# A change to a kernel

A Trainium2 kernel in raw Bass. Each change is traced through the code before it is run; then its result is given, and at the end why.

## The inputs

From the reference program:

~~~python
D_MODEL = 1024
BATCH = 1
SEQ = 2048
DEPTH = 1
MEM_LEN = 256
SB_HEADS = 4
SB_HEAD_DIM = 128
SB_WIDTH = SB_HEADS * SB_HEAD_DIM
Q_BLOCK = 128
POOL_WINDOWS = (2, 4, 8, 16)
POOL_GROUPS = 4
POOL_GROUP_DIM = 128
POOL_WIDTH = POOL_GROUPS * POOL_GROUP_DIM
LRU_BLOCKS = 8
LRU_BLOCK_DIM = 64
LRU_WIDTH = LRU_BLOCKS * LRU_BLOCK_DIM
CONV_WIDTH = 4
LRU_C = 8.0
XA_HEADS = 4
XA_HEAD_DIM = 128
XA_WIDTH = XA_HEADS * XA_HEAD_DIM
N_BRANCH = 4
BRANCH_WIDTH = 512
DN_ALPHA = (2 * DEPTH) ** 0.25
DN_BETA = (8 * DEPTH) ** -0.25
LN_EPS = 1e-5
SPLIT_SIZES = (SB_WIDTH, SB_WIDTH, SB_WIDTH, SB_WIDTH, POOL_WIDTH, POOL_WIDTH, LRU_WIDTH, LRU_WIDTH, XA_WIDTH, XA_WIDTH, N_BRANCH * D_MODEL)
IN_WIDTH = 10 * 512 + N_BRANCH * D_MODEL
kernel_name = 'hybrid_stickbreak_pool_rglru_memxattn'
_drawn_inputs = setup_inputs
def setup_inputs(seed: int = 0) -> dict:
    key = jax.random.key(seed)
    ks = jax.random.split(key, 20)
    f32 = jnp.float32
    nrm = lambda k, shape, fan_in, mult=1.0: jax.random.normal(k, shape, f32) * (fan_in ** -0.5) * mult
    x = jax.random.normal(ks[0], (BATCH, SEQ, D_MODEL), f32)
    mem = jax.random.normal(ks[1], (BATCH, MEM_LEN, D_MODEL), f32)
    w_in = nrm(ks[2], (DEPTH, D_MODEL, IN_WIDTH), D_MODEL)
    w_pool = nrm(ks[3], (DEPTH, POOL_GROUPS, POOL_GROUP_DIM, POOL_GROUP_DIM), POOL_GROUP_DIM)
    pool_scale = 1.0 + 0.02 * jax.random.normal(ks[4], (DEPTH, POOL_WIDTH), f32)
    conv_w = nrm(ks[5], (DEPTH, CONV_WIDTH, LRU_WIDTH), CONV_WIDTH)
    conv_b = 0.01 * jax.random.normal(ks[6], (DEPTH, LRU_WIDTH), f32)
    w_rg = nrm(ks[7], (DEPTH, LRU_BLOCKS, LRU_BLOCK_DIM, LRU_BLOCK_DIM), LRU_BLOCK_DIM)
    b_rg = 0.01 * jax.random.normal(ks[8], (DEPTH, LRU_WIDTH), f32)
    w_ig = nrm(ks[9], (DEPTH, LRU_BLOCKS, LRU_BLOCK_DIM, LRU_BLOCK_DIM), LRU_BLOCK_DIM)
    b_ig = 0.01 * jax.random.normal(ks[10], (DEPTH, LRU_WIDTH), f32)
    a_c = jax.random.uniform(ks[11], (DEPTH, LRU_WIDTH), f32, minval=0.9, maxval=0.999)
    sig = a_c ** (1.0 / LRU_C)
    lru_L = jnp.log(sig) - jnp.log1p(-sig)
    w_mem_kv = nrm(ks[12], (DEPTH, D_MODEL, 2 * XA_WIDTH), D_MODEL)
    w_branch = nrm(ks[13], (DEPTH, N_BRANCH, BRANCH_WIDTH, D_MODEL), BRANCH_WIDTH, DN_BETA)
    w_out = nrm(ks[14], (DEPTH, D_MODEL, D_MODEL), D_MODEL, DN_BETA)
    ln_g = 1.0 + 0.02 * jax.random.normal(ks[15], (DEPTH, D_MODEL), f32)
    ln_b = 0.02 * jax.random.normal(ks[16], (DEPTH, D_MODEL), f32)
    return {'x': x, 'mem': mem, 'w_in': w_in, 'w_pool': w_pool, 'pool_scale': pool_scale,
            'conv_w': conv_w, 'conv_b': conv_b, 'w_rg': w_rg, 'b_rg': b_rg, 'w_ig': w_ig, 'b_ig': b_ig,
            'lru_L': lru_L, 'w_mem_kv': w_mem_kv, 'w_branch': w_branch, 'w_out': w_out,
            'ln_g': ln_g, 'ln_b': ln_b}
def setup_inputs(seed=0):
    import zlib
    import numpy as np
    out = dict(_drawn_inputs(seed))
    spreads = {}
    factors = {'mem': 6.048,
     'pool_scale': 200.0,
     'conv_b': 200.0,
     'b_rg': 200.0,
     'b_ig': 200.0,
     'w_mem_kv': 5.701,
     'ln_g': 23.431,
     'ln_b': 23.421,
     'conv_w': 25.984,
     'w_rg': 64.0,
     'w_ig': 37.592,
     'lru_L': 44.536}
    for name, (base, spread) in spreads.items():
        noise = np.random.default_rng([zlib.crc32(name.encode()), seed]).standard_normal(out[name].shape)
        drawn = base * np.exp(spread * noise) if base else spread * noise
        out[name] = __import__('jax').numpy.asarray(drawn.astype(out[name].dtype))
    for name, factor in factors.items():
        out[name] = (out[name] * factor).astype(out[name].dtype)
    return out
~~~

## The kernel

This version passes the check below. Parts that the changes do not touch are left out, as marked.

~~~python
from contextlib import ExitStack
import concourse.bass as bass
from concourse import mybir
F32 = mybir.dt.float32
F32R = mybir.dt.float32r
ALU = mybir.AluOpType
ACT = mybir.ActivationFunctionType
AX_X = mybir.AxisListType.X
P = 128
SEQ = 2048
D = 1024
MEM = 256
HALVES = 2
T = SEQ // HALVES
C = 512
NC = T // C
KD = D // P
HEADS = 4
KB = HEADS
NB = 4
FT = D // P
# ... lines 22 to 55 left out
def wait_if(engine, semaphore, count):
    if count > 0:
        engine.wait_ge(semaphore, count)
# ... lines 59 to 75 left out
    g0 = half * PAIRS
# ... lines 77 to 88 left out
def build(nc, xt, xrow, memt, w8, w4, wgate, wpool, prm, cst, ln_g, ln_b, out):
    with ExitStack() as ctx:
        base = (nc.sbuf_base + 31) // 32 * 32
        KIB = 1024
        def at(name, kib, shape, dt=F32):
            return nc.alloc_sbuf_tensor_at(name, [P] + shape, dt, offset=base + int(kib * KIB))
        def sem(name):
            return ctx.enter_context(nc.semaphore(name))
        XBH = [at(f"XBH{b}", 8 * PLACE[b], [2, C], F32R) for b in range(NU)]
        XBL = [at(f"XBL{b}", 8 * PLACE[b] + 4, [2, C], F32R) for b in range(NU)]
# ... lines 99 to 103 left out
        R = 148
        RC = R + 71.25
# ... lines 106 to 116 left out
        PRM = at("PRM", RC + 2.25, [KB, P_ALL])
# ... lines 118 to 120 left out
        SM = at("SM", RC + 2.78125, [32])
# ... lines 122 to 138 left out
        GT = [ST[1], ST[2], ST[0], at("GT3", R + 28, [T])]
        YH = [at(f"YH{h}", R + k, [T], F32R) for h, k in enumerate((40, 44, 32, 36))]
        MB = [at(f"MB{i}", R + 60.25 + 4 * i, [T]) for i in range(2)]
        PS = [at(f"PS{i}", R + 32 + 4.0625 * i, [HALO + T]) for i in range(2)]
        PLH = at("PLH", R + 40.125, [T], F32R)
        PLL = at("PLL", R + 44.125, [T], F32R)
# ... lines 145 to 147 left out
        WPH = at("WPH", R + 2, [HEADS, P], F32R)
        WPL = at("WPL", R + 28, [HEADS, P], F32R)
        LI = [at(f"LI{i}", R + k, [T]) for i, k in enumerate((0, 32))]
        LR = [at(f"LR{i}", R + k, [T]) for i, k in enumerate((28, 52.03125))]
        XC = [at(f"XC{i}", R + 32 + 4 * i, [T]) for i in range(2)]
        XCH = at("XCH", R + 40, [T], F32R)
        XCL = at("XCL", R + 44, [T], F32R)
        LU = at("LU", R + 48, [4 + T])
        LG = [at(f"LG{i}", R + 52.03125 + 4 * i, [T]) for i in range(2)]
        LA, LT = at("LA", R + 60.03125, [T]), at("LT", R + 64.03125, [T])
        WGR = at("WGR", R + 68.25, [2, P])
        WGH = at("WGH", R + 69.25, [2, P], F32R)
# ... lines 160 to 171 stand in the diff
        ML = [at(f"ML{i}", 104 + 4 * i, [KD, P], F32R) for i in range(2)]
        LNG = at("LNG", R + 28, [D])
        LNB = at("LNB", R + 16, [D])
        RES = [at(f"RES{i}", R + k, [D]) for i, k in enumerate((20, 64.25, 24))]
        OR = [at(f"OR{i}", k, [KD, P]) for i, k in enumerate((112, 116, 120, 134, 124, 138, 128, 142))]
        XRAW = [at(f"XRAW{j}", R + 32 + 8 * j, [2, T]) for j in range(KD // 2)]
        CRAW = at("CRAW", 96, [C_ALL])
# ... lines 179 to 192 stand in the diff
        Z0, Z1, JX, ACC, OB = bank("Z0"), bank("Z1"), bank("JX"), bank("ACC"), bank("OB")
        ZB = [Z0, Z1, JX]
        BR = [[Z0, Z1], [ACC, OB]]
        KBANK = [ACC, OB, JX, J[2]]
        ROWS = J + [JX, Z0, Z1, ACC, OB]
        w_raw, w_hi, s_raw = [sem(f"w_raw{i}") for i in range(2)], sem("w_hi"), sem("s_raw")
        a_lo, s_lo, t_lo = sem("a_lo"), sem("s_lo"), sem("t_lo")
        pr_done, cp_done, ad_done = sem("pr_done"), sem("cp_done"), sem("ad_done")
        x_in, t_raw, x_hi, x_lo = [sem(f"x_in{i}") for i in range(KD // 2)], sem("t_raw"), sem("x_hi"), sem("x_lo")
        big_raw = [sem(f"big_raw{k}") for k in range(FT)]
        c_in, c_made, exp_l, small = sem("c_in"), sem("c_made"), sem("exp_l"), sem("small")
        m_in = [sem(f"m_in{i}") for i in range(2)]
        mk_hi, mk_kept = sem("mk_hi"), sem("mk_kept")
        mk_done, mk_free, mv_done, mv_free = sem("mk_done"), sem("mk_free"), sem("mv_done"), sem("mv_free")
        q_kept, k_kept, v_kept, y_kept = sem("q_kept"), sem("k_kept"), sem("v_kept"), sem("y_kept")
        k_hi, k_lo, q_in, q_hi, q_lo = sem("k_hi"), sem("k_lo"), sem("q_in"), sem("q_hi"), sem("q_lo")
        k_in, v_in = [sem(f"k_in{i}") for i in range(NK)], [sem(f"v_in{i}") for i in range(NV)]
        y_back = sem("y_back")
        v_tr, v_blk, never_made = sem("v_tr"), sem("v_blk"), sem("never_made")
        z_done, abs_done, exp_done, ln_done = sem("z_done"), sem("abs_done"), sem("exp_done"), sem("ln_done")
        p_done, p_masked, p_hi, p_lo = sem("p_done"), sem("p_masked"), sem("p_hi"), sem("p_lo")
        m_done, m_masked, acc_done = sem("m_done"), sem("m_masked"), sem("acc_done")
        arg_done, w_done, pv_done = sem("arg_done"), sem("w_done"), sem("pv_done")
        sig, sil, y_f, y_hi, y_lo = sem("sig"), sem("sil"), sem("y_f"), sem("y_hi"), sem("y_lo")
        b_raw, b_hi, b_lo = [sem(f"b_raw{i}") for i in range(2)], sem("b_hi"), sem("b_lo")
        branch_done, gate_sig, mu_done, merged = sem("branch_done"), sem("gate_sig"), sem("mu_done"), sem("merged")
        m_kept, mb_in, m_back = [sem(f"m_kept{i}") for i in range(2)], [sem(f"mb_in{i}") for i in range(2)], sem("m_back")
        pw_in, pw_hi, pw_lo = sem("pw_in"), sem("pw_hi"), sem("pw_lo")
        pl_f, pl_hi, pl_lo, mix_done = sem("pl_f"), sem("pl_hi"), sem("pl_lo"), sem("mix_done")
        gw_in, gw_hi, gw_lo = sem("gw_in"), sem("gw_hi"), sem("gw_lo")
        xc_act, xc_f, xc_lo = sem("xc_act"), sem("xc_f"), sem("xc_lo")
# ... lines 224 to 230 stand in the diff
        mt_hi, mt_lod, mt_lop = sem("mt_hi"), sem("mt_lod"), sem("mt_lop")
        row_done, row_free, stat_done = sem("row_done"), sem("row_free"), sem("stat_done")
        xr_in, ln_in, var_done, std_done = [sem(f"xr_in{i}") for i in range(3)], sem("ln_in"), sem("var_done"), sem("std_done")
        inv_done, scaled, o_ready, o_rest = sem("inv_done"), sem("scaled"), sem("o_ready"), sem("o_rest")
        o_out = [sem(f"o_out{i}") for i in range(3)]
# ... lines 236 to 239 left out
        def y_count(half, n, h=KB):
            return half * NB * KB * NC + (n * KB + h) * NC
        def f_count(half, n, f=FT):
            return (half * NB + n) * FT + f
        def add_count(half, n, f=FT):
            return (half * (NB - 1) + n - 1) * FT + f
        def wait_kept(engine, half, n, f):
            engine.wait_ge(m_kept[f % 2], 16 * (half * 14 + n * 4 + f // 2 + 1))
# ... lines 248 to 270 left out
        def _(sp):
# ... lines 272 to 327 left out
            def pair(g, after={}):
                for i in range(PIECES):
                    piece(g, i)
                    if i in after:
                        after[i]()
# ... lines 333 to 352 left out
            def load_merged(half, n, f):
                if f < 2:
                    wait_kept(sp, half, n - 1, f + 6)
                elif n == NB - 1 and f - 2 >= KEPT:
                    sp.wait_ge(merged, add_count(half, n, f - 1))
# ... lines 358 to 360 left out
            def keep_merged(half, n, f):
                if n:
                    sp.wait_ge(merged, add_count(half, n, f + 1))
# ... lines 364 to 379 left out
            def load_memory_keys(half, h):
                if h:
                    sp.wait_ge(sc_done, 4 * (half * HEADS + h))
                else:
                    sp.wait_ge(gates_done, 2 * HEADS * (half + 1))
                for i in range(2):
                    sp.dma_start(KM[i][:].bitcast(F32), km_keep[i, :, h * MEM:(h + 1) * MEM]).then_inc(km_back, 16)
            def load_memory_values(half, h):
                if h:
# ... lines 389 to 395 stand in the diff
                    if n == 2:
                        sp.wait_ge(y_f, y_count(half, 2))
                    elif n == 3:
                        sp.wait_ge(xo_done, NC * HEADS * (half + 1))
# ... lines 400 to 410 left out
                else:
                    def first_weights():
# ... lines 413 to 416 left out
                        else:
                            sp.wait_ge(sc_done, 4 * HEADS * (half + 1))
                        load_b(half, n, 0)
                    pair(g0, {8: first_weights})
                pair(g0 + 1, {7: first_sums, 9: lambda: load_b(half, n, 1)})
# ... lines 422 to 428 stand in the diff
                    exchange(half, n, 6)
# ... lines 430 to 463 left out
                load_x(0, j)
# ... lines 465 to 475 stand in the diff
                if r == HALVES * TB - 1:
                    sp.wait_ge(o_rest, 1)
# ... lines 478 to 490 stand in the diff
                        load_k(half, first_step(half, 0) + s)
# ... lines 492 to 494 left out
                merge(half, 0)
# ... lines 496 to 502 stand in the diff
                sp.wait_ge(branch_done, f_count(half, NB - 1))
# ... lines 504 to 509 left out
                sp.wait_ge(merged, add_count(half, NB - 1))
# ... lines 511 to 530 left out
        def _(pe):
            def pass3(to, w, x, first):
                (wh, wl), (xh, xl) = w, x
                nc.tensor.matmul(to, wh, xh, start=first, stop=True, skip_group_check=True)
                nc.tensor.matmul(to, wh, xl, start=False, stop=True, skip_group_check=True)
                return nc.tensor.matmul(to, wl, xh, start=False, stop=True, skip_group_check=True)
            def block_product(to, w, w0, b, first):
                for k in range(2):
                    mm = pass3(to[:], (w[0][:, w0 + k, :], w[1][:, w0 + k, :]), (XBH[b][:, k, :], XBL[b][:, k, :]),
# ... lines 540 to 542 left out
            def piece(g, i):
# ... lines 544 to 574 left out
                mm = block_product(to, w, w0 + i % 2 * 2, i, i in (0, 2, 4, 12))
# ... lines 576 to 579 left out
            def turn(g, part):
# ... lines 581 to 586 left out
                for j in range(4):
                    mm = nc.tensor.transpose(c[:, j * P:(j + 1) * P], v[:, (4 * part + j) * P:(4 * part + j + 1) * P],
                                             IDENT[:])
                mm.then_inc(v_tr, 1)
            def pair(g, inside={}):
                for i in range(PIECES):
                    if i in inside:
                        inside[i]()
                    piece(g, i)
            for h in range(HEADS):
                pe.wait_ge(big_raw[h], 16)
                for k in range(KD):
                    if h == 0 and k % (KD // 2) == 0:
                        pe.wait_ge(m_in[2 * k // KD], 16)
                    mm = nc.tensor.matmul(KBANK[h][:, 0:MEM], MW[:, h, k, :], MRAW[:, k, :], start=k == 0,
                                          stop=k == KD - 1)
                mm.then_inc(mk_done, 1)
            def memory_all_values():
                for k in range(HEADS, MEM_TILES):
                    pe.wait_ge(big_raw[k], 16)
                for m in range(MEM // P):
                    to = BR[0][m][:].rearrange("p (h d) -> p h d", h=HEADS)
                    for k in range(KD):
                        mm = nc.tensor.matmul(to, MRAW[:, k, m * P:(m + 1) * P], MW[:, HEADS:, k, :], start=k == 0,
# ... lines 611 to 668 left out
            def branch(half, n, i):
                for p in range(2):
# ... lines 671 to 675 left out
                    for k in range(KB):
                        for m, (w, y) in enumerate(((BH, YH), (BH, YL), (BL, YH))):
                            for c in range(NC):
                                mm = nc.tensor.matmul(BR[p][c][:], w[p][:, k, :], y[k][:, c * C:(c + 1) * C],
                                                      start=(k == 0 and m == 0), stop=(k == KB - 1 and m == 2))
                    mm.then_inc(branch_done, 1)
            def merge(half, n, inside={}):
                g0 = half * PAIRS + (M0, M1, M2, M3)[n]
                if n:
                    pair(g0, inside)
                for i in range(1, 4):
                    pair(g0 + i)
                    branch(half, n, i - 1)
                branch(half, n, 3)
            def mixing(half, h):
# ... lines 691 to 694 left out
                for c in range(NC):
                    s = slice(c * C, (c + 1) * C)
                    mm = pass3([Z0, Z1][c][:], (WPH[:, h, :], WPL[:, h, :]), (PLH[:, s], PLL[:, s]), True)
                mm.then_inc(mix_done, 1)
            def gates(half, h):
# ... lines 700 to 705 left out
                for r in range(2):
                    for c in range(NC):
                        s = slice(c * C, (c + 1) * C)
                        mm = pass3(BR[r][c][:], (WGH[:, r, :], WGL[:, r, :]), (XCH[:, s], XCL[:, s]), True)
                    mm.then_inc(gates_done, 1)
            def memory_scores(half, h):
# ... lines 712 to 716 left out
                wait_if(pe, pt_done, 4 * hh)
                for c in range(NC):
                    if c:
                        wait_if(pe, y_f, y_count(half, 3, h))
                    for t in range(C // P):
                        q = slice(c * C + t * P, c * C + (t + 1) * P)
                        to = BR[c][t // 2][:, (t % 2) * MEM:(t % 2 + 1) * MEM]
                        mm = pass3(to, (XQH[:, q], XQL[:, q]), (KM[0][:], KM[1][:]), True)
                        if t % 2:
                            mm.then_inc(sc_done, 1)
            def memory_turned(half, h):
                hh = half * HEADS + h
                for c in range(NC):
                    pe.wait_ge(nm_done, 4 * (NC * hh + c + 1))
                    for m in range(MEM // P):
                        for t in range(C // P):
                            mm = nc.tensor.transpose(BR[c][m][:, t * P:(t + 1) * P], PR[c][:, t, m * P:(m + 1) * P],
                                                     IDENT[:])
                        mm.then_inc(tr_done, 1)
# ... lines 736 to 746 stand in the diff
                pair(g0, {} if half else {4: memory_all_values})
                pair(g0 + 1)
                for h in range(HEADS):
                    attention(half, h)
                merge(half, 0)
                for h in range(HEADS):
                    pair(g0 + POOL0 + h, {8: lambda: mixing(half, h - 1)} if h else {})
                merge(half, 1, {8: lambda: mixing(half, HEADS - 1)})
                for h in range(HEADS):
                    pair(g0 + LRU0 + h, {5: lambda: gates(half, h - 1)} if h else {})
                merge(half, 2, {5: lambda: gates(half, HEADS - 1)})
                for h in range(HEADS):
                    pair(g0 + XA0 + h, {9: lambda: memory_turned(half, h - 1),
                                        12: lambda: memory_values(half, h - 1)} if h else {})
                    memory_scores(half, h)
                merge(half, 3, {9: lambda: memory_turned(half, HEADS - 1), 12: lambda: memory_values(half, HEADS - 1)})
                def part_of(t, part, ks):
                    to = ROWS[(2 * t + part) % 8]
                    for k in ks:
                        mm = pass3(to[:], (MH[t % 2][:, k, :], ML[t % 2][:, k, :]), (WO[part][0][:, k, :],
# ... lines 767 to 798 left out
        def _(act):
# ... lines 800 to 814 left out
            def second_tile(g):
                act.wait_ge(w_raw[1], 16 * (g + 1))
                wait_if(act, pr_done, PRODUCTS * g)
                nc.scalar.copy(WH2[:], RAW[1][:, 4:8, :]).then_inc(w_hi, 1)
            def gates_read(half, n, f):
                if n:
                    act.wait_ge(merged, add_count(half, n, f) + 1)
                else:
                    act.wait_ge(mu_done, f_count(half, n, f) + 1)
            def room(g, p):
# ... lines 825 to 836 left out
                elif kind == "merge" and i >= 2:
                    gates_read(half, n, 2 * i + p - 4)
                elif kind == "merge" and n == 0:
# ... lines 840 to 843 left out
                        act.wait_ge(sil, half * NB * KB + HEADS)
                    elif p:
# ... lines 846 to 851 stand in the diff
                        act.wait_ge(y_f, y_count(half, 2, HEADS - 1))
                elif kind == "pool":
# ... lines 854 to 868 left out
                elif p == 0:
                    act.wait_ge(sc_done, 4 * (half * HEADS + i))
                elif i > 1:
                    act.wait_ge(sil, (half * NB + 3) * KB + i - 1)
            def shared(g, p, c, bank, made):
                act.wait_ge(pr_done, PRODUCTS * g + made)
                nc.scalar.copy(dest(g)[p][:, c * C:(c + 1) * C], J[(g + bank) % 2][:]).then_inc(cp_done, 1)
# ... lines 876 to 906 left out
            def pair(g, after={}):
                for i in range(PIECES):
                    piece(g, i)
                    if i in after:
                        after[i]()
# ... lines 912 to 946 left out
            for dst, col, n in ((IDENT, C_ID, P), (SUFFIX, C_SUF, P), (CARRY, C_CAR, P), (DIAG, C_DIAG, P)):
                nc.scalar.copy(dst[:], CRAW[:, col:col + n]).then_inc(c_made, 1)
            nc.scalar.copy(COUNT[:].rearrange("p a b -> p (a b)"), CRAW[:, C_CNT:C_ALL]).then_inc(c_made, 1)
# ... lines 950 to 973 left out
            def load_queries(half, h):
                act.wait_ge(q_kept, 16 * (half * HEADS + h + 1))
# ... lines 976 to 982 stand in the diff
            def split_queries(half, h):
# ... lines 984 to 1036 left out
            def merge(half, n, after={}):
                g0 = half * PAIRS + (M0, M1, M2, M3)[n]
                if n:
                    pair(g0, after)
                if n % 2 == 0:
                    table(SET_EXP_TANH)
                gate(g0, 0)
                if n == 2:
                    hooks = {3: lambda: (gate(g0, 1), split_y(half, n, (2, 3))),
                             7: lambda: (split_b(half, n, 0), split_b(half, n, 1))}
                else:
                    split_b(half, n, 0)
                    split_b(half, n, 1)
                    hooks = {3: lambda: (gate(g0, 1), split_y(half, n))}
                hooks[11] = lambda: gate(g0 + 1, 0)
                pair(g0 + 1, hooks)
                for i in range(2, 4):
                    gate(g0 + i - 1, 1)
                    split_b(half, n, 2 * i - 2)
                    split_b(half, n, 2 * i - 1)
                    pair(g0 + i, {11: lambda: gate(g0 + i, 0)})
                gate(g0 + 3, 1)
                if n == NB - 1:
                    for k in range(4):
                        split_out(half, k)
                split_b(half, n, 6)
                if n == NB - 1:
                    for k in range(4, 7):
                        split_out(half, k)
                split_b(half, n, 7)
                if n == NB - 1:
                    split_out(half, 7)
# ... lines 1069 to 1133 left out
            def memory_queries(half, h):
                act.wait_ge(ad_done, 4 * (half * PAIRS + XA0 + h) + 2)
                wait_if(act, sc_done, 4 * (half * HEADS + h))
                nc.scalar.mul(XQH[:], XQR[:], SCALE).then_inc(xq_hi, 1)
            def memory_weights(half, h):
                hh = half * HEADS + h
                wait_if(act, tr_done, 4 * hh)
                for c in range(NC):
                    act.wait_ge(mx_done, 2 * (NC * hh + c) + 2)
                    for t in range(C // P):
                        k = 16 * c + t
# ... lines 1145 to 1150 stand in the diff
                g0 = half * PAIRS
                if half:
# ... lines 1153 to 1155 left out
                              3: lambda: [unit_hi(half, u) for u in (12, 13)]})
                else:
# ... lines 1158 to 1165 stand in the diff
                        nc.scalar.activation(SM[:, KB:2 * KB], SM[:, 0:KB], ACT.Exp, scale=-1.0).then_inc(exp_l, 1)
                    pair(g0, {1: lambda: [unit_hi(half, u) for u in (10, 11, 6, 7)],
# ... lines 1168 to 1173 left out
                merge(half, 0)
# ... lines 1175 to 1177 left out
                merge(half, 1, {1: lambda: (pooled(half, HEADS - 1), pool_silu(half, HEADS - 1))})
                for h in range(HEADS):
                    hooks = {8: lambda: split_gate_weights(half, h), 9: lambda: first_tap(half, h),
                             11: lambda: convolved(half, h)}
                    if h:
                        hooks[5] = lambda: gate_values(half, h - 1)
                        hooks[11] = lambda: (decays(half, h - 1), convolved(half, h), root(half, h - 1))
                    pair(g0 + LRU0 + h, hooks)
                merge(half, 2, {5: lambda: gate_values(half, HEADS - 1), 9: lambda: decays(half, HEADS - 1),
                                12: lambda: (split_y(half, 2, (0, 1)), root(half, HEADS - 1))})
                for h in range(HEADS):
                    hooks = {9: lambda: memory_queries(half, h)}
# ... lines 1190 to 1197 stand in the diff
                    if t == 1:
                        act.wait_ge(wo_dve, half * 6 + 5)
                    if t >= 2:
                        act.wait_ge(row_done, 2 * (half * TB + t - 1))
                    nc.scalar.copy(MH[t % 2][:, ks, :], MERGED[:, ks, t * P:(t + 1) * P]).then_inc(mt_hi, 1)
# ... lines 1203 to 1236 left out
        def _(dve):
            chain = [0]
            def link(ins):
                chain[0] += 1
                ins.then_inc(small, 1)
                dve.wait_ge(small, chain[0])
            V_ = nc.vector
            def unit_lo(half, u):
                raw, hi, lo = unit(u)
                dve.wait_ge(x_hi, NU * half + HI_ORDER[half].index(u) + 1)
                if u not in PLAIN:
                    dve.wait_ge(t_raw, 8 * half + SUM_ORDER[half].index(u - T2 + T4 if u in (T2, T2 + 1) else u) + 1)
                    if u in (T3, T3 + 1):
                        dve.wait_ge(t_raw, 8 * half + SUM_ORDER[half].index(u - T3 + T2) + 1)
                V_.tensor_tensor(lo, raw, hi.bitcast(F32), ALU.subtract).then_inc(x_lo, 1)
# ... lines 1252 to 1322 left out
            def pair(g, after={}):
                for i in range(PIECES):
                    piece(g, i)
                    if i in after:
                        after[i]()
# ... lines 1328 to 1439 left out
            def gated(half, n, f):
# ... lines 1441 to 1444 left out
                for c in range(NC):
                    s = slice(c * C, (c + 1) * C)
                    to = GT[f % 4][:, s] if n else MB[f % 2][:, s]
                    mm = V_.scalar_tensor_tensor(to, GT[f % 4][:, s], 1.0, BR[f % 2][c][:], ALU.add, ALU.mult)
# ... lines 1449 to 1461 left out
            def merge(half, n, after={}):
                g0 = half * PAIRS + (M0, M1, M2, M3)[n]
                if n:
                    pair(g0, after)
                hooks = {5: lambda: rest_y(half, n)}
                if n == 2:
                    hooks = {1: lambda: recur(half, HEADS - 1), 5: lambda: rest_y(half, n, (2, 3))}
                pair(g0 + 1, hooks)
                for i in range(2, 4):
                    for f in (2 * i - 4, 2 * i - 3):
                        gated(half, n, f)
                        add(half, n, f)
                    pair(g0 + i)
                if n < NB - 1:
                    for f in range(4, 8):
                        gated(half, n, f)
                        add(half, n, f)
                    return
                rest_out(half, 0)
                rest_out(half, 2)
                gated(half, n, 4)
                rest_out(half, 4)
                gated(half, n, 5)
                rest_out(half, 5)
                rest_out(half, 6)
                gated(half, n, 6)
                add(half, n, 6)
                rest_rows(half, 0, slice(0, 6), 1)
                rest_out(half, 7)
                gated(half, n, 7)
                add(half, n, 7)
# ... lines 1493 to 1527 left out
            def convolve(half, h):
                xc = XC[h % 2]
                dve.wait_ge(xc_act, 4 * (half * HEADS + h) + 3)
                for j in range(1, TAPS):
                    mm = V_.scalar_tensor_tensor(xc[:], LU[:, 1 + j:1 + j + T], PRM[:, h, j:j + 1], xc[:], ALU.mult,
# ... lines 1533 to 1541 left out
            def convolved(half, h):
                dve.wait_ge(xc_act, 4 * (half * HEADS + h) + 4)
                V_.tensor_tensor(XCL[:], XC[h % 2][:], XCH[:].bitcast(F32), ALU.subtract).then_inc(xc_lo, 1)
            def recur(half, h):
# ... lines 1546 to 1550 left out
                link(V_.scalar_tensor_tensor(r, LI[h // 3][:], 1.0, r, ALU.add, ALU.mult))
                link(V_.scalar_tensor_tensor(r, r, 0.5 * ROOT_DOWN, XC[h % 2][:], ALU.mult, ALU.mult))
                link(V_.tensor_copy(SM2[:, 0:1], HSTATE[:, h:h + 1]))
                link(V_.tensor_tensor_scan(LT[:], LA[:], r, SM2[:, 0:1], ALU.mult, ALU.add))
                link(V_.tensor_copy(HSTATE[:, h:h + 1], LT[:, T - 1:T]))
                dve.wait_ge(sil, (half * NB + 2) * KB + h + 1)
                for c in range(NC):
                    s = slice(c * C, (c + 1) * C)
                    V_.tensor_tensor(Y[h][:, s], LT[:, s], Y[h][:, s], ALU.mult).then_inc(y_f, 1)
            def memory_max(half, h):
                hh = half * HEADS + h
                wait_if(dve, ex_done, 4 * NC * hh)
                for c in range(NC):
                    m = 16 * c + 4
                    for i in range(2):
                        dve.wait_ge(sc_done, 2 * (NC * hh + c) + i + 1)
                        V_.reduce_max(SM[:, m + 2 * i:m + 2 * i + 2], BR[c][i][:].rearrange("p (t m) -> p t m", t=2),
                                      AX_X, negate=True).then_inc(mx_done, 1)
            def memory_norm(half, h):
                hh = half * HEADS + h
# ... lines 1571 to 1578 stand in the diff
            def memory_queries(half, h):
                dve.wait_ge(xq_hi, half * HEADS + h + 1)
                V_.scalar_tensor_tensor(XQL[:], XQR[:], SCALE, XQH[:].bitcast(F32), ALU.mult, ALU.subtract
                                        ).then_inc(xq_lo, 1)
            def memory_turned(half, h):
                hh = half * HEADS + h
# ... lines 1585 to 1594 stand in the diff
                    dve.wait_ge(xo_done, NC * hh + c + 1)
                    dve.wait_ge(sil, (half * NB + 3) * KB + h + 1)
                    y = Y[h][:, c * C:(c + 1) * C]
                    V_.tensor_tensor(y, BR[1][c][:], y, ALU.mult).then_inc(y_f, 1)
            def rest_rows(half, t, ks, count):
# ... lines 1600 to 1602 left out
                V_.tensor_tensor(ML[t][:, ks, :], MERGED[:, ks, t * P:(t + 1) * P], MH[t][:, ks, :].bitcast(F32),
                                 ALU.subtract).then_inc(mt_lod, 1)
# ... lines 1605 to 1621 left out
            def normed(half, t):
# ... lines 1623 to 1625 left out
                V_.reciprocal(ln[:, L_INV:L_INV + 1], ln[:, L_STD:L_STD + 1]).then_inc(inv_done, 1)
# ... lines 1627 to 1629 left out
            for half in range(HALVES):
                g0 = half * PAIRS
                if half:
                    for u in SUM_ORDER[half][4:]:
                        x_sum(half, u)
                    unit_lo(half, 6)
                    unit_lo(half, 7)
                    pair(g0, {1: lambda: [unit_lo(half, u) for u in (8, 9)],
                              5: lambda: [unit_lo(half, u) for u in (10, 11, 12, 13)]})
# ... lines 1639 to 1642 left out
                    pair(g0 + 1, {1: lambda: last_rows(TB - 2), 6: lambda: last_rows(TB - 1)})
                else:
# ... lines 1645 to 1654 stand in the diff
                    attention(half, h)
                output(half, HEADS - 1, 1)
                if half == 0:
                    decay_rates()
                merge(half, 0)
                for h in range(HEADS):
                    hooks = {9: lambda: windows(half, h, (0, 1)), 11: lambda: windows(half, h, (2, 3)),
                             13: lambda: differences(half, h)}
                    if h:
                        hooks[4] = lambda: silu(half, 1, h - 1, PG[(h - 1) % 2][:])
                        hooks[8] = lambda: mixed(half, h - 1)
                    pair(g0 + POOL0 + h, hooks)
                merge(half, 1, {4: lambda: silu(half, 1, HEADS - 1, PG[(HEADS - 1) % 2][:]),
                                8: lambda: mixed(half, HEADS - 1)})
                for h in range(HEADS):
                    hooks = {9: lambda: convolve(half, h), 13: lambda: convolved(half, h)}
                    if h:
                        hooks[11] = lambda: (silu(half, 2, h - 1, LG[(h - 1) % 2][:]), variance(half, h - 1))
# ... lines 1673 to 1683 left out
                for h in range(HEADS):
                    hooks = hooks_of(h - 1) if h else {}
# ... lines 1686 to 1713 left out
        def _(pool):
# ... lines 1715 to 1751 left out
            def pair(g, after={}):
                for i in range(PIECES):
                    piece(g, i)
                    if i in after:
                        after[i]()
# ... lines 1757 to 1788 left out
            def merge(half, n, after={}):
                g0 = half * PAIRS + (M0, M1, M2, M3)[n]
                if n:
                    pair(g0, after)
                if n == 2:
                    pair(g0 + 1, {11: lambda: (rest_b(half, n, 0), rest_b(half, n, 1))})
                else:
                    rest_b(half, n, 0)
                    rest_b(half, n, 1)
                    pair(g0 + 1)
                for i in range(2, 4):
                    rest_b(half, n, 2 * i - 2)
                    rest_b(half, n, 2 * i - 1)
                    pair(g0 + i)
                if n == NB - 1:
                    rest_out(half, 1)
                rest_b(half, n, 6)
                if n == NB - 1:
                    add(half, 4)
                rest_b(half, n, 7)
                if n == NB - 1:
                    rest_out(half, 3)
                    add(half, 5)
# ... lines 1812 to 1910 left out
~~~

## The check

Each version is built for the chip and then run in the instruction-level simulator with its race detector on. The run must end, and the outputs must be finite and agree with the reference within bounds. A version can fail by a data race, a semaphore race, a deadlock, NaN or inf, wrong values, a read of memory that it has not written, or a refusal by the build. The simulator fills memory that was never written with NaN and refuses most reads of bytes that still belong to an earlier tile.

## Change 1, to the kernel above

~~~diff
--- before.py
+++ after.py
@@ -160,12 +160,13 @@
         WGL = at("WGL", R + 70.25, [2, P], F32R)
         XQH = at("XQH", R + 32, [T], F32R)
         PR = [at(f"PR{c}", R + 36 + 4 * c, [C // P, MEM]) for c in range(NC)]
-        PT = [at(f"PT{c}", R + k, [MEM // P, C]) for c, k in enumerate((44, 60.25))]
+        PTH = [at(f"PTH{c}", R + k, [MEM // P, C], F32R) for c, k in enumerate((44, 60.25))]
+        PTL = [at(f"PTL{c}", R + k, [MEM // P, C], F32R) for c, k in enumerate((0, 64.25))]
         XQL = at("XQL", R + 48, [T], F32R)
         XQR = at("XQR", R + 48, [T])
         AG = [at(f"AG{i}", R + 52 + 4 * i, [T]) for i in range(2)]
         KM = [at(f"KM{i}", R + 68.25 + i, [MEM], F32R) for i in range(2)]
-        VM = at("VM", R + 70.25, [MEM // P, P])
+        VM = [at(f"VM{i}", R + k, [MEM // P, P], F32R) for i, k in enumerate((70.25, 28))]
         WO = [[at(f"WO{i}H", 32 * i, [KD, C], F32R), at(f"WO{i}L", 32 * i + 16, [KD, C], F32R)] for i in range(2)]
         MERGED = at("MERGED", 64, [FT, T])
         MH = [at(f"MH{i}", 96 + 4 * i, [KD, P], F32R) for i in range(2)]
@@ -179,14 +180,14 @@
         MW = at("MW", 32, [MEM_TILES, KD, P])
         MRAW = at("MRAW", 104, [KD, MEM])
         KMA = [at(f"KMA{i}", R + 24 + 4 * i, [HEADS, MEM], F32R) for i in range(2)]
-        VMA = at("VMA", R + 64.25, [HEADS, MEM // P, P])
+        VMA = [at(f"VMA{i}", R + k, [HEADS, MEM // P, P], F32R) for i, k in enumerate((60.25, 64.25))]
         pk_q = nc.dram_tensor("pk_q", (HALVES, HEADS, P, T), F32).ap()
         pk_k = nc.dram_tensor("pk_k", (HEADS, P, SEQ // P, 2, P), F32).ap()
         pk_v = nc.dram_tensor("pk_v", (HEADS, P, SEQ), F32).ap()
         pk_y = nc.dram_tensor("pk_y", (2, P, T), F32).ap()
         pk_m = nc.dram_tensor("pk_m", (FT, P, T), F32).ap()
         km_keep = nc.dram_tensor("km_keep", (2, P, HEADS * MEM), F32).ap()
-        vm_keep = nc.dram_tensor("vm_keep", (P, HEADS * MEM), F32).ap()
+        vm_keep = nc.dram_tensor("vm_keep", (2, P, HEADS * MEM), F32).ap()
         def bank(name):
             return ctx.enter_context(nc.psum_tensor(name, [P, C], F32))
         J = [bank(f"J{i}") for i in range(3)]
@@ -224,7 +225,7 @@
         gates_done, l_sig, l_act = sem("gates_done"), sem("l_sig"), sem("l_act")
         l_var, l_root = sem("l_var"), sem("l_root")
         km_back, vm_back, xq_hi, xq_lo = sem("km_back"), sem("vm_back"), sem("xq_hi"), sem("xq_lo")
-        sc_done, xm_step, mx_done, ex_done = sem("sc_done"), sem("xm_step"), sem("mx_done"), sem("ex_done")
+        sc_done, pt_hi, mx_done, ex_done = sem("sc_done"), sem("pt_hi"), sem("mx_done"), sem("ex_done")
         nm_done, tr_done, pt_done, xo_done = sem("nm_done"), sem("tr_done"), sem("pt_done"), sem("xo_done")
         wo_hi = sem("wo_hi")
         wo_dve, wo_pool = sem("wo_dve"), sem("wo_pool")
@@ -389,7 +390,10 @@
                     sp.wait_ge(xo_done, NC * (half * HEADS + h))
                 else:
                     sp.wait_ge(gates_done, 2 * HEADS * (half + 1))
-                sp.dma_start(VM[:].rearrange("p m d -> p (m d)"), vm_keep[:, h * MEM:(h + 1) * MEM]).then_inc(vm_back, 16)
+                    sp.wait_ge(merged, add_count(half, 2))
+                for i in range(2):
+                    sp.dma_start(VM[i][:].rearrange("p m d -> p (m d)").bitcast(F32),
+                                 vm_keep[i, :, h * MEM:(h + 1) * MEM]).then_inc(vm_back, 16)
             def merge(half, n):
                 g0 = half * PAIRS + (M0, M1, M2, M3)[n]
                 def first_sums():
@@ -422,7 +426,6 @@
                 pair(g0 + 2, {4: lambda: exchange(half, n, 0), 9: lambda: load_b(half, n, 2)})
                 if n == 2:
                     load_memory_keys(half, 0)
-                    load_memory_values(half, 0)
                 if n < NB - 1:
                     pair(g0 + 3, {4: lambda: exchange(half, n, 2), 9: lambda: load_b(half, n, 3)})
                     exchange(half, n, 4)
@@ -465,11 +468,13 @@
             sp.dma_start(CRAW[:], cst).then_inc(c_in, 16)
             sp.dma_start(PRM[:], prm).then_inc(c_in, 16)
             load_w(1, 0)
-            sp.wait_ge(mk_free, HEADS)
-            sp.wait_ge(mv_free, MEM // P)
-            for i in range(2):
-                sp.dma_start(km_keep[i], KMA[i][:].rearrange("p h m -> p (h m)").bitcast(F32)).then_inc(mk_kept, 16)
-            sp.dma_start(vm_keep, VMA[:].rearrange("p h m d -> p (h m d)")).then_inc(mk_kept, 16)
+            def keep_memory():
+                sp.wait_ge(mk_free, HEADS)
+                for i in range(2):
+                    sp.dma_start(km_keep[i], KMA[i][:].rearrange("p h m -> p (h m)").bitcast(F32)).then_inc(mk_kept, 16)
+                sp.wait_ge(mv_free, MEM // P)
+                for i in range(2):
+                    sp.dma_start(vm_keep[i], VMA[i][:].rearrange("p h m d -> p (h m d)").bitcast(F32)).then_inc(mk_kept, 16)
             def store_rows(half, t):
                 r = half * TB + t
                 sp.wait_ge(o_ready, r + 1)
@@ -478,13 +483,13 @@
                 sp.dma_start(out[r * P:(r + 1) * P, :], RES[t % 3][:]).then_inc(o_out[t % 3], 16)
             for half in range(HALVES):
                 g0 = half * PAIRS
-                pair(g0)
+                pair(g0, {} if half else {13: keep_memory})
                 def last_rows():
                     if half:
                         for t in (TB - 2, TB - 1):
                             store_rows(half - 1, t)
                 def first_keys():
-                    sp.wait_ge(mk_kept, 48)
+                    sp.wait_ge(mk_kept, 64)
                     sp.wait_ge(x_lo, NU * (half + 1))
                     wait_if(sp, o_out[1], 16 * 3 * half)
                     for s in range(NK):
@@ -496,7 +501,9 @@
                 for n, first in enumerate((POOL0, LRU0, XA0)):
                     for h in range(HEADS):
                         hooks = {5: lambda: load_gate_weights(half, h)} if n == 1 else {}
-                        if n == 2 and h:
+                        if n == 2 and not h:
+                            hooks = {5: lambda: load_memory_values(half, h)}
+                        elif n == 2:
                             hooks = {0: lambda: load_memory_keys(half, h), 13: lambda: load_memory_values(half, h)}
                         pair(g0 + first + h, hooks)
                     merge(half, n + 1)
@@ -736,11 +743,10 @@
             def memory_values(half, h):
                 hh = half * HEADS + h
                 pe.wait_ge(pt_done, 4 * (hh + 1))
-                pe.wait_ge(vm_back, 16 * (hh + 1))
+                pe.wait_ge(vm_back, 32 * (hh + 1))
                 for c in range(NC):
                     for m in range(MEM // P):
-                        mm = nc.tensor.matmul(BR[1][c][:], VM[:, m, :], PT[c][:, m, :], start=m == 0,
-                                              stop=m == MEM // P - 1)
+                        mm = pass3(BR[1][c][:], (VM[0][:, m, :], VM[1][:, m, :]), (PTH[c][:, m, :], PTL[c][:, m, :]), m == 0)
                     mm.then_inc(xo_done, 1)
             for half in range(HALVES):
                 g0 = half * PAIRS
@@ -846,6 +852,8 @@
                         act.wait_ge(m_done, S_END[half])
                 elif kind == "merge":
                     gates_read(half, n - 1, 2 * i + p + 4)
+                    if n == 3 and i:
+                        act.wait_ge(xo_done, NC * HEADS * (half + 1))
                     if n == 1 and i:
                         act.wait_ge(mix_done, HEADS * (half + 1))
                     if n == 2 and i:
@@ -976,7 +984,7 @@
                 wait_if(act, z_done, first_step(half, h))
                 if h == 0:
                     act.wait_ge(x_lo, NU * (half + 1))
-                    act.wait_ge(mk_kept, 48)
+                    act.wait_ge(mk_kept, 64)
                     wait_if(act, o_out[0], 16 * 3 * half)
                     wait_if(act, o_out[2], 16 * 2 * half)
                 act.dma_start(QR[:], pk_q[half, h]).then_inc(q_in, 16)
@@ -1145,6 +1153,15 @@
                         nc.scalar.activation(PR[c][:, t, :], BR[c][t // 2][:, (t % 2) * MEM:(t % 2 + 1) * MEM],
                                              ACT.Exp, bias=SM[:, k + 4:k + 5],
                                              accum_out=SM[:, k + 8:k + 9]).then_inc(ex_done, 1)
+            def memory_turned(half, h):
+                hh = half * HEADS + h
+                wait_if(act, xo_done, NC * hh)
+                for c in range(NC):
+                    for m in range(MEM // P):
+                        act.wait_ge(tr_done, 2 * (NC * hh + c) + m + 1)
+                        if h == 0 and c:
+                            wait_kept(act, half, 2, 6)
+                        nc.scalar.copy(PTH[c][:, m, :], BR[c][m][:]).then_inc(pt_hi, 1)
             def memory_silu(half, h):
                 silu_of(half, 3, h, half * PAIRS + XA0 + h, AG[h % 2][:])
             for half in range(HALVES):
@@ -1158,8 +1175,8 @@
                     def values_out():
                         for m in range(MEM // P):
                             act.wait_ge(mv_done, m + 1)
-                            nc.scalar.copy(VMA[:, :, m, :], BR[0][m][:].rearrange("p (h d) -> p h d", h=HEADS)
-                                           ).then_inc(mv_free, 1)
+                            nc.scalar.copy(VMA[0][:, :, m, :], BR[0][m][:].rearrange("p (h d) -> p h d", h=HEADS)
+                                           ).then_inc(mk_hi, 1)
                     def exponential_of_rates():
                         act.wait_ge(small, 2)
                         table(SET_EXP_TANH)
@@ -1190,8 +1207,10 @@
                     if h:
                         hooks[1] = lambda: memory_weights(half, h - 1)
                         hooks[5] = lambda: memory_silu(half, h - 1)
+                        hooks[8] = lambda: memory_turned(half, h - 1)
                     pair(g0 + XA0 + h, hooks)
-                merge(half, 3, {1: lambda: memory_weights(half, HEADS - 1), 5: lambda: memory_silu(half, HEADS - 1)})
+                merge(half, 3, {1: lambda: memory_weights(half, HEADS - 1), 5: lambda: memory_silu(half, HEADS - 1),
+                                8: lambda: memory_turned(half, HEADS - 1)})
                 def split_rows(t, ks):
                     act.wait_ge(merged, add_count(half, NB - 1, ks.stop))
                     act.wait_ge(m_back, 16 * KEPT * (half + 1))
@@ -1571,8 +1590,7 @@
                 for c in range(NC):
                     m = 16 * c
                     dve.wait_ge(ex_done, 4 * (NC * hh + c + 1))
-                    V_.reciprocal(SM[:, m + 12:m + 16], SM[:, m + 8:m + 12]).then_inc(xm_step, 1)
-                    dve.wait_ge(xm_step, NC * hh + c + 1)
+                    link(V_.reciprocal(SM[:, m + 12:m + 16], SM[:, m + 8:m + 12]))
                     for t in range(C // P):
                         V_.tensor_scalar(PR[c][:, t, :], PR[c][:, t, :], SM[:, m + 12 + t:m + 13 + t], None,
                                          ALU.mult).then_inc(nm_done, 1)
@@ -1585,10 +1603,11 @@
                 wait_if(dve, xo_done, NC * hh)
                 for c in range(NC):
                     for m in range(MEM // P):
-                        dve.wait_ge(tr_done, 2 * (NC * hh + c) + m + 1)
+                        dve.wait_ge(pt_hi, 2 * (NC * hh + c) + m + 1)
                         if h == 0 and c:
-                            wait_kept(dve, half, 2, 6)
-                        V_.tensor_copy(PT[c][:, m, :], BR[c][m][:]).then_inc(pt_done, 1)
+                            wait_kept(dve, half, 2, 7)
+                        V_.tensor_tensor(PTL[c][:, m, :], BR[c][m][:], PTH[c][:, m, :].bitcast(F32), ALU.subtract
+                                         ).then_inc(pt_done, 1)
             def memory_output(half, h):
                 hh = half * HEADS + h
                 for c in range(NC):
@@ -1645,10 +1664,15 @@
                     unit_lo(0, 6)
                     x_sum(0, T4 + 1)
                     unit_lo(0, 7)
+                    def memory_values_rest():
+                        for m in range(MEM // P):
+                            dve.wait_ge(mk_hi, HEADS + m + 1)
+                            V_.tensor_tensor(VMA[1][:, :, m, :], BR[0][m][:].rearrange("p (h d) -> p h d", h=HEADS),
+                                             VMA[0][:, :, m, :].bitcast(F32), ALU.subtract).then_inc(mv_free, 1)
                     pair(g0, {1: lambda: [unit_lo(0, u) for u in (8, 9)],
-                              5: lambda: [unit_lo(0, u) for u in (10, 11, 12, 13)]})
+                              5: lambda: [unit_lo(0, u) for u in (10, 11, 12, 13)], 9: memory_values_rest})
                     pair(g0 + 1)
-                dve.wait_ge(mk_kept, 48)
+                dve.wait_ge(mk_kept, 64)
                 for h in range(HEADS):
                     if h == 0:
                         V_.tensor_scalar(NEVER[:], DIAG[:], -1.0, 1e30, ALU.add, ALU.mult).then_inc(never_made, 1)
~~~

### Trace

1. Hunks in order.
 - Layout: `PT` becomes `PTH` (R+44, R+60.25) and `PTL` (R+0, R+64.25), 4 KiB each. `VM` becomes two 1 KiB F32R tiles at R+70.25 and R+28.
 - `VMA` becomes two 4 KiB F32R tiles at R+60.25 and R+64.25; `vm_keep` gains a leading 2.
 - `xm_step` is dropped and `pt_hi` is new.
 - SP: `load_memory_values` issues two DMAs and waits on `merged` for h=0. Its h=0 call moves from merge 2 to XA pair 0, hook 5. The keeping of memory becomes `keep_memory` at hook 13 of the first pair. `mk_kept` goes from 48 to 64.
 - PE: `memory_values` uses `pass3` and `vm_back` 32 per head.
 - ACT: `room` waits on `xo_done` for n==3 and i>0. `memory_turned` is new at hook 8. `values_out` writes `VMA[0]` and increments `mk_hi`.
 - DVE: the reciprocal uses `link`, `PTL` is a subtraction, and `memory_values_rest` is new at hook 9.

2. Counts. Two kept key DMAs plus two value DMAs give 4×16 = 64, matching all three changed waits. `vm_back` rises 32 per head: head 0 waits 32, head 3 of half 0 waits 128, head 3 of half 1 waits 256. A later head's DMAs are issued only after `xo_done` reaches NC*(half*HEADS+h), hence after PE passed the earlier wait, so no early increments can fill that count. For head 0 of half 1, the wait on `gates_done` plays that part.

3. `pt_hi` and `pt_done`. Each rises 4 per head. For hh=0, c=1, m=1, ACT waits `tr_done` 4, copies, and makes `pt_hi` 4; DVE waits `2 * (NC * hh + c) + m + 1` = 4. PE waits `pt_done` 4*(hh+1). ACT and DVE read the same bank BR[c][m], but one after the other through `pt_hi`. PE then writes BR[1][c] only after `pt_done`, which follows both reads. No bank collision here.

4. `PTH[1]` lies on MB0 and `PTL[1]` on MB1. Are the stores of merge 2 finished? `wait_kept(act, half, 2, 6)` waits m_kept[0] ≥ 16*(14*half+12), and `wait_kept(dve, half, 2, 7)` waits m_kept[1] for the same number: the right parities. Merge 3's loads into MB come after `sp.wait_ge(xo_done, NC * HEADS * (half + 1))`, if that printed branch belongs to `first_sums`, as its place suggests. The next head's overwrite is held by `wait_if(act, xo_done, NC*hh)` and its DVE twin.

5. `PTL[0]` at R+0 and `VM[1]` at R+28 (GT3). The base of `ST` is left out, but LI[0] and WPH sit at R+0..4 and are guarded as GT[2] is, at i>0. Merge 2's use of GT3 ends at `merged` = 24*half+16, which is `add_count(half, 2)`, and SP waits for that. Merge 3's rewrite of GT[2] and GT[3] happens at i ≥ 1, behind the new `xo_done` wait. These closings stand.

6. Could that wait lock up? `xo_done` for head 3 needs PE at position 12 of merge 3's first pair, DVE's `PTL`, and ACT's hook 8 of the same pair. ACT reaches `room` for i=1 only later. ACT at hook 8 waits for PE's transposes before piece 9, and PE pieces up to 8 need ACT pieces whose waits are left out. The printed lines show no cycle. DVE's hook numbers are unseen.

7. `pass3` in `memory_values`. With m=0 the first matmul has start=True, the other five False, in one bank, in PE order. Shapes are stationary [128,128] and moving [128,512], all F32R. The start clears the bank once, as the Trainium skill's PSUM page requires for a group. `VM` is filled through a F32 bitcast from tiles that ACT and DVE wrote as F32R, the route `KM` already takes.

8. The `link` change. `small` is raised and awaited through one counter on DVE; the one printed foreign wait is `act.wait_ge(small, 2)`, early on. The reciprocal's write is ordered before the scalar reads, as `xm_step` did. `mk_hi` goes 4, 5, 6 from ACT and DVE waits HEADS+m+1 = 5, 6: correct.

9. `keep_memory` at SP hook 13 waits `mv_free` 2, raised by DVE's hook 9 of the same pair; that is fed by ACT's `values_out` and PE's position 4. SP's own loads for that pair precede it. No cycle shows.

10. `VMA[0]` at R+60.25..R+64.25. Who else holds these bytes in the first pair? `XRAW` is at `R + 32 + 8 * j`, shape [2, T], 8 KiB; j=3 spans R+56..R+64. The old VMA began at R+64.25, past it. So 3.75 KiB of XRAW[3], most of its second row, is now overwritten by `values_out`.

11. Is XRAW[3] dead by then? `values_out` waits only on `mv_done`, raised by PE at position 4 of pair g0, before piece 4. DVE's raw-minus-hi passes `V_.tensor_tensor(lo, raw, hi.bitcast(F32), ALU.subtract)` for units 8, 9 are at DVE hook 1 and for 10 to 13 at hook 5. Units outside `PLAIN` wait on `t_raw`, so their raw is a computed sum. Plain units wait for no sum, so their raw is the loaded x in `XRAW`. All eight sums appear to be issued before `unit_lo(0, 7)` (`x_sum(0, T4 + 1)` then `unit_lo(0, 7)`), and some plain units are likely among 8 to 13. The definition of `unit` is left out, so this mapping is inferred.

12. Is there any chain from the `unit_lo` of a late unit to the ACT copy? PE needs `x_lo` of a late unit only for its late piece, while `memory_all_values` comes before piece 4. `values_out` has no `x_lo` wait. Elsewhere the code does guard reuse: `sp.wait_ge(x_lo, NU * (half + 1))` in `first_keys` and the same in `load_queries`. ACT's hook number for `values_out` is left out; only a hook after ACT has seen the last pieces' `pr_done` would order it. DVE's `memory_values_rest` at hook 9 must follow it, and that makes so late a hook unlikely. This suspicion stays open and points to an ACT write unordered with a DVE read.

13. After keeping, the region's later users, among them MB0 by DVE and the attention tiles loaded by SP, come behind `mk_kept` 64. Those are ordered.

14. Weighing. The counts, the PSUM handover, and R+0, R+28, MB0 and MB1 all close. The open place is `VMA[0]` over XRAW[3], with no wait on `x_lo` in `values_out`. The detector would be expected to report that in the first pair, ahead of any wrong value. The unseen hook position and unit map leave real room for a pass. The forecast is a data race between ACT's copy into `VMA[0]` and the DVE read of the raw x of a late unit.

Verdict before the run: it fails with a data race (chance of passing: 40 in 100).

### Result

The version read memory that it had not written, or went out of bounds.

~~~text
RuntimeError: Attempt to read data for sbuf tensor XRAW3_234 (id: 191) accessed memory that's potentially conflicting with
  - VMA0_240 (line 94, 
~~~

## Trying a fix

Steps 10 to 12 already found this fault: the refused read is of `XRAW3`, which ends at R+64, and the conflicting tile `VMA0` starts at R+60.25. The message is cut after `line 94,`. The repair can put the early ACT write off `XRAW3`. Swapping the two offsets does so and adds no wait to ACT, whose hook is unprinted.

~~~diff
--- before.py
+++ after.py
@@ -181,5 +181,5 @@
         MRAW = at("MRAW", 104, [KD, MEM])
         KMA = [at(f"KMA{i}", R + 24 + 4 * i, [HEADS, MEM], F32R) for i in range(2)]
-        VMA = [at(f"VMA{i}", R + k, [HEADS, MEM // P, P], F32R) for i, k in enumerate((60.25, 64.25))]
+        VMA = [at(f"VMA{i}", R + k, [HEADS, MEM // P, P], F32R) for i, k in enumerate((64.25, 60.25))]
         pk_q = nc.dram_tensor("pk_q", (HALVES, HEADS, P, T), F32).ap()
         pk_k = nc.dram_tensor("pk_k", (HEADS, P, SEQ // P, 2, P), F32).ap()
~~~

`VMA[0]` returns to the bytes of the old `VMA`, which ACT wrote at the same hook. `VMA[1]` takes R+60.25, but DVE writes it at hook 9, after its own `unit_lo` reads at hooks 1 and 5. Those waited for `x_hi` and `t_raw`, so the other engines' reads of `XRAW[3]` are likely finished too. Sizes and counts stay. What remains is a fault hidden behind this one: ACT's unprinted waits, or another user of R+0 or R+28. Chance of passing: 77 in 100.

The patched version passed the check.

The run confirms that the swapped offsets end the refusal; the patched version was not run on a chip. The overlap of bytes remains, now between `XRAW[3]` and `VMA[1]`, but its writer is DVE at hook 9, behind DVE's own raw reads. So it cures the fault without a new wait and keeps the whole change. "Those waited for `x_hi` and `t_raw`" is too broad: `unit_lo` waits `t_raw` only under `if u not in PLAIN:`. That the other engines' reads were over rested on left-out lines.

## Why change 1 failed

The rule is the checker's: it refuses a read of bytes that another tensor has since overwritten. Before the change, the ACT copy in `values_out` needed no wait on the readers of the raw x, because its destination began a quarter KiB past their last tile. The reading instruction is not named.

A chip could be harmed too: where the copy comes before the read, the read returns memory values in place of x. Not run on a chip.

The trace in hindsight. Step 10 found the right bytes, and step 12 that no wait protects them; the kind of failure forecast in step 14 was wrong. It said "The detector would be expected to report that in the first pair", without asking whether the simulator's check on ownership of bytes speaks first. When the copy runs before the late read, the read itself is refused. PE's `memory_all_values` sits at position 4, and nothing printed puts the late reads of the raw x ahead of ACT's copy, so the printed lines leave room for that order, though ACT's hook for `values_out` is left out.

Step 14 also gave "real room for a pass", although step 12 had found no wait that protects the bytes. The remaining closings are not contradicted: the patched version keeps those lines and passes.

To carry over. When a change moves a fixed-address buffer that a compute instruction writes, compare its byte range with every tensor still to be read at that time; if nothing, neither a wait nor an explicit drain, puts the new write after the last read of an overlapping tensor, the change is unsafe, and where the write runs first this simulator refuses most such reads.
